# A change to a kernel

A Trainium2 kernel in Tile. Each change is traced through the code before it is run; then its result is given, and at the end why.

## The inputs

From the reference program:

~~~python
D_MODEL = 1024
BATCH = 1
SEQ = 1024
DEPTH = 1
DEC_BATCH = 1
DEC_SEQ = 1024
PAST_LEN = 128
ATT_HEADS = 8
HEAD_DIM = 64
ATT_WIDTH = ATT_HEADS * HEAD_DIM
SSM_WIDTH = D_MODEL - ATT_WIDTH
SSM_GROUP_CH = 16
SSM_GROUPS = SSM_WIDTH // SSM_GROUP_CH
SSM_STATE = 64
MIX_WIDTH = ATT_WIDTH + SSM_WIDTH
IN_COLS = 3 * ATT_WIDTH + SSM_WIDTH
D_FF = 4 * D_MODEL
PLE_DIM = 256
NUM_BUCKETS = 32
REL_MAX_DISTANCE = 1024
DIL_WINDOWS = (128, 512, 2048)
DIL_RATES = (1, 4, 16)
DT_MIN = 0.001
DT_MAX = 0.1
RMS_EPS = 1e-6
NEG_INF = -1e30
kernel_name = 'hybrid_s5_dilated_attention_encoder'
_first_inputs = setup_inputs
_narrow_inputs = setup_inputs
~~~

The reference program's inputs, by name, type and shape:

~~~text
x_prompt: float32 [1, 1024, 1024]
x_sample: float32 [1, 1024, 1024]
p_prompt: float32 [1, 1, 1024, 256]
p_sample: float32 [1, 1, 1024, 256]
rel_bias: float32 [32, 8]
g_mix: float32 [1, 1024]
w_in: float32 [1, 1024, 2048]
ssm_a_re: float32 [1, 2, 32, 64]
ssm_a_im: float32 [1, 2, 32, 64]
ssm_log_dt: float32 [1, 2, 32]
ssm_b_re: float32 [1, 2, 32, 64, 16]
ssm_b_im: float32 [1, 2, 32, 64, 16]
ssm_c_re: float32 [1, 2, 32, 16, 64]
ssm_c_im: float32 [1, 2, 32, 16, 64]
ssm_d: float32 [1, 32, 16]
w_glu: float32 [1, 512, 512]
b_glu: float32 [1, 512]
g_att_out: float32 [1, 512]
g_ssm_out: float32 [1, 512]
w_out: float32 [1, 1024, 1024]
g_mlp: float32 [1, 1024]
w_mlp1: float32 [1, 1024, 4096]
w_mlp2: float32 [1, 4096, 1024]
g_ple: float32 [1, 1024]
w_ple_gate: float32 [1, 1024, 1024]
w_ple_proj: float32 [1, 256, 1024]
g_final: float32 [1024]
~~~

## The kernel

This version passes the check below. Parts that the changes do not touch are left out, as marked.

~~~python
import math
from contextlib import ExitStack
import concourse.bass as bass
import concourse.tile as tile
from concourse import mybir
from concourse._compat import with_exitstack
from concourse.masks import make_identity
F32 = mybir.dt.float32
F32R = mybir.dt.float32r
BF16 = mybir.dt.bfloat16
I32 = mybir.dt.int32
AF = mybir.ActivationFunctionType
ALU = mybir.AluOpType
PSUM = bass.MemoryType.PSUM
P = 128
S = 1024
D = 1024
NG = 32
NCK = 128
NEG = -1e30
def exp_accurate(nc, pool, out, z, n):
    MAGIC = 12582912.0
    k = pool.tile([P, n], F32, tag="ex_k", name="ex_k")
    r = pool.tile([P, n], F32, tag="ex_r", name="ex_r")
    q = pool.tile([P, n], F32, tag="ex_q", name="ex_q")
    ki = pool.tile([P, n], I32, tag="ex_i", name="ex_i")
    v = nc.vector
    v.tensor_scalar(r, z, -87.0, 88.0, op0=ALU.max, op1=ALU.min)
    v.tensor_scalar(k, r, 1.4426950408889634, MAGIC, op0=ALU.mult, op1=ALU.add)
    v.tensor_scalar(k, k, MAGIC, None, op0=ALU.subtract)
    v.scalar_tensor_tensor(r, k, -0.693359375, r, op0=ALU.mult, op1=ALU.add)
    v.scalar_tensor_tensor(r, k, 2.12194440054690583e-4, r, op0=ALU.mult, op1=ALU.add)
    v.tensor_scalar(q, r, 1.0 / 5040.0, None, op0=ALU.mult)
    for c in (1.0 / 720.0, 1.0 / 120.0, 1.0 / 24.0, 1.0 / 6.0, 0.5, 1.0):
        v.scalar_tensor_tensor(q, q, c, r, op0=ALU.add, op1=ALU.mult)
    v.tensor_scalar(k, k, 127.0, 8388608.0, op0=ALU.add, op1=ALU.mult)
    v.tensor_copy(ki, k)
    v.scalar_tensor_tensor(out, q, 1.0, ki.bitcast(F32), op0=ALU.add, op1=ALU.mult)
def cmul(eng, o_re, o_im, a_re, a_im, b_re, b_im, t1, t2):
    eng.tensor_tensor(t1, a_re, b_re, op=ALU.mult)
    eng.tensor_tensor(t2, a_im, b_im, op=ALU.mult)
    eng.tensor_tensor(o_re, t1, t2, op=ALU.subtract)
    eng.tensor_tensor(t1, a_re, b_im, op=ALU.mult)
    eng.tensor_tensor(t2, a_im, b_re, op=ALU.mult)
    eng.tensor_tensor(o_im, t1, t2, op=ALU.add)
def ssm_params(nc, c, pool, ps, ident, a_re, a_im, log_dt, b_re, b_im, c_re, c_im, d, mask16):
    v = nc.vector
    W = NG
    def t(name, shape=None):
        return pool.tile([P] + (shape or [W]), F32, tag=name, name=name)
    def keep(name, shape):
        return c.tile([P] + shape, F32, tag=name, name=name)
# ... lines 53 to 56 left out
    pst = ps.tile([P, 4, P], F32, tag="gp", name="p_ps")
# ... lines 58 to 79 left out
    MAGIC = 12582912.0
    C1, C2, C3 = 6.28125, 0.00193500518798828125, 3.0199159819e-07
    v.tensor_scalar(kk, af, 1.0 / (2.0 * math.pi), MAGIC, op0=ALU.mult, op1=ALU.add)
    v.tensor_scalar(kk, kk, MAGIC, None, op0=ALU.subtract)
    for cc in (C1, C2, C3):
        v.scalar_tensor_tensor(af, kk, -cc, af, op0=ALU.mult, op1=ALU.add)
    PI = 3.1415925
    v.tensor_scalar(af, af, -PI, PI, op0=ALU.max, op1=ALU.min)
    v.scalar_tensor_tensor(kk, af, -1.0, af, op0=ALU.mult, op1=ALU.max)
    v.tensor_scalar(kk, kk, -1.0, math.pi / 2, op0=ALU.mult, op1=ALU.add)
# ... lines 90 to 100 left out
        def b(x):
            return x[:, k:k + 1].to_broadcast([P, k, W])
# ... lines 103 to 113 left out
    v.reciprocal(inv, x1)
    v.tensor_scalar(am1, pw_re[:, 1], -1.0, None, op0=ALU.add)
    v.tensor_tensor(x1, am1, are, op=ALU.mult)
    v.tensor_tensor(x2, pw_im[:, 1], aim, op=ALU.mult)
# ... lines 118 to 138 left out
    def b8(x):
        return x.unsqueeze(2).to_broadcast([P, W, 8])
# ... lines 141 to 157 left out
class Ssm:
    def __init__(self, nc, tabs, pool, ps, pk, ident, b_re, b_im, c_re, c_im, d, mask16, u_scr, y_scr):
        self.nc, self.tabs, self.pool, self.ps, self.pk, self.ident = nc, tabs, pool, ps, pk, ident
        self.io = (b_re, b_im, c_re, c_im, d)
        self.mask16, self.u_scr, self.y_scr = mask16, u_scr, y_scr
        self.st = {}
    def t(self, name, shape, tag=None, bufs=1):
        return self.pool.tile([P] + shape, F32, tag=tag or name, name=name, bufs=bufs)
    def tables(self, b):
        t, g0 = self.t, 4 * b
        low, high = (x[:, :, g0:g0 + 4] for x in self.tabs[0:2])
        ec, es = t("s_ec", [4, 8, 16]), t("s_es", [4, 8, 16])
        y = t("s_y1", [2, 4, 8, 16], "s_r0")
        sh = [P, 4, 8, 16]
        h = [high[:, i].unsqueeze(3).to_broadcast(sh) for i in range(2)]
        w = [low[:, i].unsqueeze(2).to_broadcast(sh) for i in range(2)]
        cmul(self.nc.gpsimd, ec, es, h[0], h[1], w[0], w[1], y[:, 0], y[:, 1])
        self.st["e", b] = tuple(x.rearrange("p g h l -> p g (h l)") for x in (ec, es))
# ... lines 176 to 178 left out
        _, _, _, _, pwt_re, pwt_im, _, fre, fim = self.tabs
# ... lines 180 to 199 left out
    def head(self, b):
        nc, t, v, e, g0 = self.nc, self.t, self.nc.vector, self.nc.gpsimd, 4 * b
        rho = self.tabs[6]
        u, _, wt = self.st["in", b]
        ec, es = self.st["e", b]
        w = t("s_w", [2, 4, P])
        for i in range(2):
            pw = self.ps.tile([P, 4, P], F32, tag="gp", name="s_pw")
# ... lines 208 to 217 left out
        for g in range(0, 4, 2):
            for i, dst in enumerate((bre, bim)):
                pb = self.ps.tile([P, 2, 256], F32, tag="gp", name="s_pb")
# ... lines 221 to 223 left out
        C_, S_ = self.tb(ec), self.tb(es)
# ... lines 225 to 231 left out
        def flat(x):
            return x.rearrange("p a b -> p (a b)")
# ... lines 234 to 246 left out
    def q4(x):
        return x.rearrange("p g (q c) -> p g q c", q=2)
    @staticmethod
    def tb(x):
        return x.unsqueeze(2).to_broadcast([P, 4, 2, NCK])
    def outputs(self, b):
        nc, t, v, g0 = self.nc, self.t, self.nc.vector, 4 * b
        ps, ident = self.pk, self.ident
        _, _, c_re, c_im, d = self.io
        _, _, pv_re, pv_im, _, _, _, _, _ = self.tabs
# ... lines 257 to 265 left out
        pc = ps.tile([P, 4, P], F32, tag="gk", name="s_pc")
# ... lines 267 to 285 left out
        for dr in range(2):
            n = slice(64 * dr, 64 * dr + 64)
            pk = ps.tile([P, 4, P], F32, tag="gk", name="s_pk")
            for g in range(4):
                for x, vx in enumerate((vre, vim)):
                    nc.tensor.matmul(pk[0:16, g], bb[n, x, g],
                                     vx[n, g, 2 * dr:2 * dr + 8].rearrange("p s h -> p (s h)"), start=x == 0, stop=x == 1)
            pks.append(pk[0:16])
        kff = kf[0:16].rearrange("p g a b -> p g (a b)")
        nc.scalar.copy(kff[:, :, 0:128], pks[1])
# ... lines 296 to 301 left out
    def shifts(self, b):
        vre, vim, kf = self.st["out", b]
        tt = self.t("s_t", [4, P])
        for s in range(8):
            self.nc.sync.dma_start(out=tt[16 * s:16 * s + 16],
                                   in_=kf[0:16].rearrange("p g a b -> p g (a b)")[:, :, 16 * (7 - s):16 * (7 - s) + 128])
        self.st["out", b] = (vre, vim, tt)
    def back(self, b):
        e, v = self.nc.gpsimd, self.nc.vector
        ec, es = self.st["e", b]
        sre, bim, t1, sim = self.st["h", b]
        C_, S_, q4 = self.tb(ec), self.tb(es), self.q4
        x = self.t("s_x", [4, 256], "s_r0")
        e.tensor_tensor(q4(t1), q4(sre), C_, op=ALU.mult)
        v.tensor_tensor(q4(bim), q4(sim), C_, op=ALU.mult)
        e.tensor_tensor(q4(x), q4(sim), S_, op=ALU.mult)
        v.tensor_tensor(q4(sre), q4(sre), S_, op=ALU.mult)
        e.tensor_tensor(t1, t1, x, op=ALU.add)
        v.tensor_tensor(bim, bim, sre, op=ALU.subtract)
    def tail(self, b):
# ... lines 322 to 324 left out
        _, bim, t1, _ = self.st["h", b]
        y = t("s_y", [4, 256], "s_t2")
        for g in range(0, 4, 2):
            py = self.ps.tile([P, 2, 256], F32, tag="gp", name="s_py")
# ... lines 329 to 352 left out
def rstd_newton(nc, ss, n_feat, shape, tags, names):
    v = nc.vector
    a, r, q = (pl.tile([P] + shape, F32, tag=tag, name=names + x) for (pl, tag), x in zip(tags, "arq"))
    v.tensor_scalar(a, ss, 1.0 / n_feat, 1e-6, op0=ALU.mult, op1=ALU.add)
    v.tensor_scalar(r.bitcast(I32), a.bitcast(I32), -0.5, 1597463007.0, op0=ALU.mult, op1=ALU.add)
    for _ in range(3):
        if shape == [1]:
            v.scalar_tensor_tensor(q, r, a, r, op0=ALU.mult, op1=ALU.mult)
        else:
            v.tensor_tensor(q, r, r, op=ALU.mult)
            v.tensor_tensor(q, q, a, op=ALU.mult)
# ... lines 364 to 366 left out
class Act:
    def __init__(self, pool, halves=(0, 1)):
        self.pool = pool
        self.hi, self.lo = {}, {}
        for th in halves:
            self.half(th)
    def half(self, th):
        for kq in range(2):
            for d, n in ((self.hi, "h"), (self.lo, "l")):
                d[kq, th] = self.pool.tile([P, 4, 512], F32R, tag="act", name=f"act{n}{kq}{th}")
    def rhs(self, k, th):
        return self.hi[k // 4, th][:, k % 4], self.lo[k // 4, th][:, k % 4]
    def lhs(self, k, T):
        c = slice(P * (T % 4), P * (T % 4) + P)
        return self.hi[k // 4, T // 4][:, k % 4, c], self.lo[k // 4, T // 4][:, k % 4, c]
    def put(self, nc, kq, T, ps):
        c = slice(P * (T % 4), P * (T % 4) + P)
        hi, lo = self.hi[kq, T // 4][:, :, c], self.lo[kq, T // 4][:, :, c]
        nc.scalar.copy(hi, ps)
        return nc.vector.tensor_tensor(lo, ps, hi.bitcast(F32), op=ALU.subtract)
def mm3(nc, out, l, r, first, last):
    nc.tensor.matmul(out, l[0], r[0], start=first, stop=False)
    nc.tensor.matmul(out, l[1], r[0], start=False, stop=False)
    nc.tensor.matmul(out, l[0], r[1], start=False, stop=last)
class Weights:
    def __init__(self, nc, raw, pool, lo_eng):
        self.nc, self.raw, self.pool, self.lo_eng = nc, raw, pool, lo_eng
    def load(self, src, shape, eng=None):
        nc = self.nc
        eng = eng or self.lo_eng
        w = self.raw.tile([P] + shape, F32, tag="raw", name="wraw")
        hi = self.pool.tile([P] + shape, F32R, tag="wh", name="whi")
        lo = self.pool.tile([P] + shape, F32R, tag="wl", name="wlo")
        nc.sync.dma_start(out=w, in_=src)
        nc.scalar.copy(hi, w)
        eng.tensor_tensor(lo, w, hi.bitcast(F32), op=ALU.subtract)
        return hi, lo
    def cols(self, w, c0, nk=8, eng=None):
        return self.load(w[:, c0:c0 + P].rearrange("(k p) c -> p k c", p=P), [nk, P], eng)
    def rows(self, w, k0, c0, width=512):
        return self.load(w[P * k0:P * k0 + 2 * P, c0:c0 + width].rearrange("(k p) c -> p k c", p=P), [2, width])
def tok_rows(ap, T):
    return ap[P * T:P * T + P]
NL = 896
LOAD_AHEAD = 300
FIRST_AHEAD = 2500
FIRST_AT = 7
FINAL_AFTER = 0
U_DVE = (1, 3)
U_AT = {5: [(0, 1)], 3: [(4, 1)], 7: [(4, 0)]}
GLU_END = 4
ATT_AT = 5
GLU_AT = (1,3)
def bias_lines(nc, pool, ps, rel_bias, onehot, maskadd, lines):
    oh = pool.tile([P, NL], F32, name="oh")
    rb = pool.tile([P, P], F32, name="rb")
    ma = pool.tile([8, NL], F32, name="ma")
    ln = pool.tile([8, NL], F32, name="ln")
    nc.sync.dma_start(out=oh, in_=onehot)
    nc.sync.dma_start(out=ma, in_=maskadd)
    nc.vector.memset(rb, 0.0)
    nc.sync.dma_start(out=rb[0:32, 0:8], in_=rel_bias)
    for i in range(2):
        c = slice(448 * i, 448 * i + 448)
        pl = ps.tile([P, 448], F32, tag="gp", name="b_ps")
        nc.tensor.matmul(pl, rb, oh[:, c], start=True, stop=True)
        nc.vector.tensor_tensor(ln[:, c], pl[0:8], ma[:, c], op=ALU.add)
    nc.sync.dma_start(out=lines, in_=ln.unsqueeze(1).to_broadcast([8, P, NL]))
def rstd_rows(nc, small, srcs, n, junks):
    m = len(srcs)
    ss = small.tile([P, m], F32, tag="ss", name="ss")
    for i, src in enumerate(srcs):
        nc.scalar.activation(junks[i], src, AF.Square, accum_out=ss[:, i:i + 1])
    return rstd_newton(nc, ss, n, [m], [(small, "na"), (small, "nr"), (small, "nq")], "n")
def norm_to_act(nc, small, ps, tag, ident, act, T0, srcs, dsts, gbc, nk=8, junks=None):
    r = rstd_rows(nc, small, srcs, nk * P, junks or dsts)
    last = None
    for t, (src, dst) in enumerate(zip(srcs, dsts)):
        nc.vector.scalar_tensor_tensor(dst, src, r[:, t:t + 1], gbc, op0=ALU.mult, op1=ALU.mult)
        for kq in range(nk // 4):
            pt = ps.tile([P, 4, P], F32, tag=tag, name="n_ps")
            for i in range(4):
                k = 4 * kq + i
                nc.tensor.transpose(pt[:, i], dst[:, P * k:P * k + P], ident)
            last = act.put(nc, kq, T0 + t, pt)
    return last
class PhaseA:
    def __init__(self, nc, tc, ctx, early, g_mix, w_in, ident, scr):
        self.nc, self.w_in, self.ident, self.scr = nc, w_in, ident, scr
        self.wraw = early
        def pool(name, bufs, **k):
            return ctx.enter_context(tc.tile_pool(name=name, bufs=bufs, reuse_waits="tile", **k))
        self.actp = pool("Aa", 8)
        self.wp = pool("Aw", 5)
        self.zp = pool("Az", 3)
        self.sm = pool("As", 4)
        self.pg = pool("Ag", 3, space=PSUM)
        self.pp = pool("Agp", 2, space=PSUM)
        self.gbc = early.tile([P, 2, 640], F32, tag="bt", name="gmix", bufs=1).rearrange("p a b -> p (a b)")[:, 0:D]
        self.g_mix = g_mix
        self.last = None
        self.W = Weights(nc, self.wraw, self.wp, nc.vector)
    def norm(self, x, xp, groups=(4, 4), loads=()):
        nc = self.nc
        act = Act(self.actp)
        T = 0
        for gi, n in enumerate(groups):
            xts = []
            for t in range(n):
                xt = xp.tile([P, D], F32, tag="xt", name="xt")
                nc.sync.dma_start(out=xt, in_=tok_rows(x, T + t))
                xts.append(xt)
            if loads:
                loads[gi]()
            junks = [xp.tile([P, D], BF16, tag="junk", name="junk", bufs=1) for _ in range(n)]
            self.last = norm_to_act(nc, self.sm, self.pt, "tp", self.ident, act, T, xts, xts, self.gbc, 8, junks)
            T += n
        return act
    def moved(self, act, store):
        dr = self.scr["act"]
        tiles = [d[kq, th] for th in range(2) for d in (act.hi, act.lo) for kq in range(2)]
        for i, t in enumerate(tiles):
            t = t.bitcast(F32).rearrange("p k c -> p (k c)")
            if store:
                self.nc.sync.dma_start(out=dr[i], in_=t)
            else:
                self.nc.sync.dma_start(out=t, in_=dr[i])
        return act
    def wu(self, f, eng=None):
        return self.W.cols(self.w_in, 1536 + P * f, eng=eng)
    def fm(self, act, th, wb):
        o = self.pg.tile([P, 512], F32, tag="g", name="ag")
        for k in range(8):
            mm3(self.nc, o, (wb[0][:, k], wb[1][:, k]), act.rhs(k, th), k == 0, k == 7)
        return o
    def u(self, s, act, wbs):
        nc, scr = self.nc, self.scr
        for th in range(2):
            for f in range(4):
                o = self.fm(act, th, wbs[f])
                us = self.zp.tile([P, 8, 64], F32, tag="z", name="us")
                nc.scalar.copy(us, o.rearrange("p (c s) -> p s c", s=8))
                for g in range(8):
                    nc.sync.dma_start(out=scr["u"][8 * f + g, :, :, s, 64 * th:64 * th + 64].rearrange("s h c -> h s c"),
                                      in_=us[16 * g:16 * g + 16])
    def wqk(self, pp):
        return [(nm, i, 2 * pp + k, self.W.cols(self.w_in, 512 * i + P * (2 * pp + k)))
                for k in range(2) for i, nm in enumerate(("zq", "zk"))]
    def qk(self, s, act, between):
        nc, scr = self.nc, self.scr
        for pp in range(2):
            ws = self.wqk(pp)
            for th in range(2):
                between(2 * pp + th)
                c = slice(512 * th, 512 * th + 512)
                for nm, i, p, wb in ws:
                    o = self.fm(act, th, wb)
                    z = self.zp.tile([P, 2, 512], F32R, tag="z", name="z")
                    sc = 0.125 if i == 0 else 1.0
                    nc.scalar.activation(z[:, 0], o, AF.Copy, scale=sc)
                    nc.vector.scalar_tensor_tensor(z[:, 1], o, sc, z[:, 0].bitcast(F32), op0=ALU.mult, op1=ALU.subtract)
                    nc.sync.dma_start(out=scr[nm, s, p][:, :, c].rearrange("x p c -> p x c"), in_=z.bitcast(F32))
    def v(self, s, act, between=None):
        nc, scr = self.nc, self.scr
        wbs = [self.W.rows(self.w_in, 2 * i, 1024) for i in range(4)]
        for T in range(8):
            if between and T == 4:
                between()
            o = self.pg.tile([P, 512], F32, tag="g", name="ag")
            for k in range(8):
                wb = wbs[k // 2]
                mm3(nc, o, act.lhs(k, T), (wb[0][:, k % 2], wb[1][:, k % 2]), k == 0, k == 7)
            z = self.zp.tile([P, 2, 512], F32R, tag="z", name="zv")
# ... lines 540 to 548 left out
class PhaseB:
    def __init__(self, nc, tc, ctx, early, ident, scr):
        self.nc, self.tc, self.ident, self.scr = nc, tc, ident, scr
        self.early = early
        def pool(name, bufs, **k):
            return ctx.enter_context(tc.tile_pool(name=name, bufs=bufs, reuse_waits="tile", **k))
# ... lines 555 to 558 left out
        self.ap = pool("Ba", 1)
        self.sm = pool("Bsm", 2)
        self.np = pool("Bn", 5)
        self.ld.append(pool("Bl1", 1))
        self.ps_s = pool("Bps", 2, space=PSUM)
        self.ps_o = pool("Bpo", 1, space=PSUM)
# ... lines 565 to 567 left out
    def pair(self, s, p, n):
        nc, scr, ident = self.nc, self.scr, self.ident
# ... lines 570 to 572 left out
        def first(shape, dt, tag, name):
            if n % 2:
                return ld.tile(shape, dt, tag=name, name=name)
            return self.early.tile(shape, dt, tag=tag, name=name, bufs=3 if tag == "raw" else 1)
        with self.tc.high_priority(offset=FIRST_AHEAD if n == 0 else LOAD_AHEAD):
            for h in range(2):
                t = first([P, S], F32R, "raw", f"q{h}") if h == 0 else ld.tile([P, S], F32R, tag=f"q{h}", name=f"q{h}")
                r = slice(64 * h, 64 * h + 64)
                nc.sync.dma_start(out=t.bitcast(F32), in_=scr["zq", s, p][:, r])
                q.append(t)
                ks = []
                for hl in range(2):
                    t = first([P, S], F32R, "raw", f"k{h}{hl}") if h == 0 else ld.tile([P, S], F32R, tag=f"k{h}{hl}", name=f"k{h}{hl}")
                    nc.sync.dma_start(out=t.bitcast(F32), in_=scr["zk", s, p][hl, r].unsqueeze(0).to_broadcast([2, 64, S]))
                    ks.append(t)
                k.append(ks)
            for hl in range(2):
                zv = scr["zv", s][hl][:, P * p:P * p + P]
                a = ld.tile([P, 4, 2, P], F32R, tag=f"vc{hl}", name=f"vc{hl}")
                for r in range(4):
                    nc.sync.dma_start(out=a[:, r].bitcast(F32),
                                      in_=zv[64:1088].rearrange("(f m r) e -> r m f e", m=P, r=4)[r])
                vc.append(a)
                b = ld.tile([P, 9, P], F32R, tag=f"v64{hl}", name=f"v64{hl}")
                nc.sync.dma_start(out=b.bitcast(F32), in_=zv.rearrange("(j m) e -> m j e", m=P))
                v64.append(b)
            bt = first([P, 2, 640], F32, "bt", "bt")
            lines = scr["lines"]
            for h in range(2):
# ... lines 602 to 604 left out
        sta = self.sm.tile([P, 2, 2, 8], F32, tag="sta", name="sta")
        stb = self.sm.tile([P, 4, 2, 2, 2], F32, tag="stb", name="stb")
        ota = self.op.tile([P, S], F32, tag="ota", name="ota")
        otb = self.op.tile([P, S], F32, tag="otb", name="otb")
        for blk in range(8):
            isA, b = blk < 4, blk % 4
            po = self.ps_o.tile([P, 2, 256], F32, tag="po", name="po")
            for h in range(2):
                pss = self.ps_s.tile([P, 2, 256], F32, tag="ps", name="pss")
                sb = self.sp.tile([P, 2, 256], F32, tag="sb", name="sb")
                for u in range(2):
                    w = slice(0, 256)
                    if isA:
                        i = 2 * b + u
                        w = slice(64 if i == 0 else 0, 192 if i == 7 else 256)
                        ql = q[h][:, P * i:P * i + P]
                        kr = [k[h][hl][:, P * i - 64 + w.start:P * i - 64 + w.stop] for hl in range(2)]
                        bias = bt[:, h, w]
                        nm, dn = sta[:, 0, h, i:i + 1], sta[:, 1, h, i:i + 1]
                    else:
                        ql = q[h][:, 512 * u + b:512 * u + b + 509:4]
                        kr = [k[h][hl][:, b:S:4] for hl in range(2)]
# ... lines 627 to 632 left out
                    if w.stop < 256:
                        v.memset(sb[:, u, w.stop:256], 0.0)
                    v.tensor_tensor_reduce(out=sb[:, u, w], in0=pss[:, u, w], in1=bias, op0=ALU.add, op1=ALU.min,
                                           scale=-1.0, scalar=1e30, accum_out=nm)
                    nc.scalar.activation(sb[:, u, w], sb[:, u, w], AF.Exp, bias=nm, scale=-1.0, accum_out=dn)
                pt = self.ps_t.tile([P, 4, P], F32, tag="pt", name="pt")
                for u in range(2):
                    for kt in range(2):
                        slot = 2 * u + kt if isA else 2 * kt + u
                        nc.tensor.transpose(pt[:, slot], sb[:, u, P * kt:P * kt + P], ident)
                hi = self.ptp.tile([P, 4, P], F32R, tag="pth", name="pth")
                lo = self.ptp.tile([P, 4, P], F32R, tag="ptl", name="ptl")
                nc.scalar.copy(hi, pt)
                v.tensor_tensor(lo, pt, hi.bitcast(F32), op=ALU.subtract)
                out = po[:, h]
                if isA:
                    seq = [([x[:, 2 * b + 1] for x in v64], slice(1, 3), slice(0, 256)),
                           ([x[:, 2 * b] for x in v64], slice(0, 1), slice(0, 128)),
                           ([x[:, 2 * b + 2] for x in v64], slice(3, 4), slice(128, 256))]
                else:
                    seq = [([x[:, b, kt] for x in vc], slice(2 * kt, 2 * kt + 2), slice(0, 256)) for kt in range(2)]
                for n_, (hl, part) in enumerate(((0, hi), (1, hi), (0, lo))):
                    for m_, (vv, sl, oc) in enumerate(seq):
                        nc.tensor.matmul(out[:, oc], vv[hl], part[:, sl].rearrange("p a c -> p (a c)"),
                                         start=n_ + m_ == 0, stop=n_ == 2 and m_ == len(seq) - 1)
            for h in range(2):
                rows = slice(64 * h, 64 * h + 64)
                if isA:
                    nc.scalar.copy(ota[rows, 256 * b:256 * b + 256], po[rows, h])
                else:
                    nc.scalar.copy(otb[rows, b:S:4], po[rows, h])
        sd = scr["st", s, p]
        nc.sync.dma_start(out=sd, in_=stb.rearrange("p r k h f -> p (r k h f)"))
        sx = self.sm.tile([P, 4, 2, 2, 2], F32, tag="sx", name="sx")
        nc.sync.dma_start(out=sx.rearrange("p j k h f -> p j (k h f)"),
                          in_=bass.AP(sd.tensor, sd.offset, [[8, P], [1024, 4], [1, 8]]))
        def tk(x):
            return x.rearrange("p h (f j) -> p j h f", j=4)
        m = self.sm.tile([P, 2, 8], F32, tag="m", name="m")
        ea = self.sm.tile([P, 2, 8], F32, tag="ea", name="ea")
        eb = self.sm.tile([P, 2, 8], F32, tag="eb", name="eb")
        dn = self.sm.tile([P, 2, 8], F32, tag="dn", name="dn")
        v.tensor_tensor(tk(m), tk(sta[:, 0]), sx[:, :, 0], op=ALU.min)
        v.tensor_tensor(ea, m, sta[:, 0], op=ALU.subtract)
        v.tensor_tensor(tk(eb), tk(m), sx[:, :, 0], op=ALU.subtract)
# ... lines 678 to 685 left out
        at = self.ap.tile([P, 8, 2, 64], F32, tag="at", name="at")
        tb = self.ap.tile([P, 4, 2, 64], F32, tag="tb", name="tb")
        for tq in range(2):
            for src, w, dst in ((ota, ea, at[:, 4 * tq:4 * tq + 4]), (otb, eb, tb)):
                if n == 7 and src is otb:
                    px = self.ps_s.tile([P, 4, P], F32, tag="ps", name="px")
                elif n == 7 and tq == 1:
                    px = self.ps_o.tile([P, 4, P], F32, tag="po", name="px")
                else:
                    px = self.ps_x.tile([P, 4, P], F32, tag="px", name="px")
                for i in range(4):
                    T = 4 * tq + i
                    nc.tensor.transpose(px[:, i], src[:, P * T:P * T + P], ident)
                ww = w[:, :, 4 * tq:4 * tq + 4].rearrange("p h t -> p t h").unsqueeze(3).to_broadcast([P, 4, 2, 64])
                v.tensor_tensor(dst, px.rearrange("p t (h e) -> p t h e", h=2), ww, op=ALU.mult)
            (v if n == 7 else nc.gpsimd).tensor_tensor(at[:, 4 * tq:4 * tq + 4], at[:, 4 * tq:4 * tq + 4], tb, op=ALU.add)
        nc.sync.dma_start(out=scr["att", s][:, :, P * p:P * p + P].rearrange("t p e -> p t e"),
                          in_=at.rearrange("p t h e -> p t (h e)"))
class Glu:
    def __init__(self, nc, tc, ctx, io, ident, ones, scr, ps):
        self.nc, self.io, self.ident, self.ones, self.scr, self.ps = nc, io, ident, ones, scr, ps
        def pool(name, bufs, **k):
            return ctx.enter_context(tc.tile_pool(name=name, bufs=bufs, reuse_waits="tile", side="right", **k))
        self.one = pool("G1", 1)
        self.two = pool("G2", 2)
        self.W = Weights(nc, self.two, self.two, nc.gpsimd)
        self.cols = self.one.tile([P, 8], F32, name="cols")
        nc.sync.dma_start(out=self.cols[:, 0:4], in_=io["b_glu"].rearrange("(f p) -> p f", p=P))
        nc.sync.dma_start(out=self.cols[:, 4:8], in_=io["g_ssm_out"].rearrange("(f p) -> p f", p=P))
        nc.vector.tensor_scalar(self.cols, self.cols, 0.5, None, op0=ALU.mult)
    def run(self, s):
        nc, io, scr, cols = self.nc, self.io, self.scr, self.cols
# ... lines 718 to 720 left out
        for f in range(4):
            yt = self.two.tile([P, 8, NCK], F32, tag="yt", name="yt")
            nc.sync.dma_start(out=yt, in_=scr["y"][8 * f:8 * f + 8, :, :, s].rearrange("g h t c -> (g h) t c"))
            g_ = self.one.tile([P, S], F32, tag=f"g{f}", name=f"g{f}")
            z = yt.rearrange("p s c -> p (s c)")
            e = self.one.tile([P, S], F32, tag="ge", name="ge")
# ... lines 727 to 730 left out
            v.scalar_tensor_tensor(g_.rearrange("p (c s) -> p s c", s=8), e.rearrange("p (s c) -> p s c", s=8), 1.0, yt,
                                   op0=ALU.add, op1=ALU.mult)
            gt.append(g_)
        for th in range(2):
            c = slice(512 * th, 512 * th + 512)
            hi = self.one.tile([P, 4, 512], F32R, tag="ghi", name="ghi")
            lo = self.one.tile([P, 4, 512], F32R, tag="glo", name="glo")
# ... lines 738 to 740 left out
            for f in range(4):
                wb = self.W.cols(io["w_glu"], P * f, 4)
                o = self.ps.tile([P, 512], F32, tag="gp", name="glu")
                for k in range(4):
                    mm3(nc, o, (wb[0][:, k], wb[1][:, k]), (hi[:, k], lo[:, k]), k == 0, k == 3)
                sg = self.two.tile([P, 512], F32, tag="sg", name="sg")
                nc.scalar.activation(sg, o, AF.Tanh, bias=cols[:, f:f + 1], scale=0.5)
                v.scalar_tensor_tensor(gt[f][:, c], sg, 1.0, gt[f][:, c], op0=ALU.add, op1=ALU.mult)
            sq = self.one.tile([P, 4, 512], F32, tag="ghi", name="sq")
# ... lines 750 to 752 left out
            o = self.ps.tile([P, 512], F32, tag="gp", name="ssq")
# ... lines 754 to 757 left out
            dg = self.two.tile([P, 4, P], F32, tag="sg", name="dg")
            sh = [P, 4, P]
            v.tensor_tensor(dg, self.ident.unsqueeze(1).to_broadcast(sh), r.unsqueeze(2).to_broadcast(sh), op=ALU.mult)
            r = self.ps.tile([P, 512], F32, tag="gp", name="rows")
# ... lines 762 to 765 left out
class AttNorm:
    def __init__(self, nc, pool, tag, small, ps, ptag, ident, g, io, scr, load=False):
        self.nc, self.pool, self.tag, self.small, self.ps, self.ptag = nc, pool, tag, small, ps, ptag
        self.ident, self.scr, self.g = ident, scr, g
        if load:
            nc.sync.dma_start(out=g, in_=io["g_att_out"].partition_broadcast(P))
    def put(self, nc, kq, T, ps):
        o = self.pool.tile([P, 4, P], F32, tag=self.tag, name="ato")
        nc.scalar.copy(o, ps)
        nc.sync.dma_start(out=self.scr["mixa", self.s][:, :, P * T:P * T + P].rearrange("f p c -> p f c"), in_=o)
    def run(self, s, T0, n):
        nc = self.nc
        self.s = s
        ats = []
        for t in range(n):
            at = self.pool.tile([P, 512], F32, tag=self.tag, name="att")
            nc.sync.dma_start(out=at, in_=self.scr["att", s][T0 + t])
            ats.append(at)
        junk = self.pool.tile([P, 512], F32, tag=self.tag, name="junk")
        norm_to_act(nc, self.small, self.ps, self.ptag, self.ident, self, T0, ats, ats, self.g, 4, [junk] * n)
class Blocks:
    def __init__(self, pool):
        self.pool = pool
        self.b = {}
    def half(self, i):
        for j in range(2):
            self.b[i, j] = self.pool.tile([P, 4, 512], F32, tag="act", name=f"blk{i}{j}")
    def put(self, nc, kq, T, ps):
        return nc.scalar.copy(self.b[T // 4, kq][:, :, P * (T % 4):P * (T % 4) + P], ps)
class PhaseC:
    def __init__(self, nc, tc, ctx, bp, io, ident, scr):
        self.nc, self.tc, self.io, self.ident, self.scr = nc, tc, io, ident, scr
        self.bp = bp
        def pool(name, bufs, **k):
            return ctx.enter_context(tc.tile_pool(name="C" + name, bufs=bufs, reuse_waits="tile", **k))
# ... lines 801 to 806 left out
        self.gp = pool("g", 1)
        self.sm = pool("n", 4)
        self.pm1 = pool("p1", 3, space=PSUM)
        self.pm2 = pool("p2", 5, space=PSUM)
    def gvec(self, src, n):
        g = self.gp.tile([P, D], F32, tag="gbc", name="gbc")
        self.nc.sync.dma_start(out=g[:, 0:n], in_=src.partition_broadcast(P))
        return g[:, 0:n]
    def norm(self, h, gb, a, i):
        a.half(i)
        fts = [self.sp.tile([P, D], F32, tag="s", name="ft") for _ in range(4)]
        junks = [self.gp.tile([P, D], BF16, tag="junk", name="junk") for _ in range(4)]
        norm_to_act(self.nc, self.sm, self.pm1, "m1", self.ident, a, 4 * i, h[4 * i:4 * i + 4], fts, gb, 8, junks)
    def split(self, pool, tag, src, shape, lo_eng):
        hi = pool.tile([P] + shape, F32R, tag=tag[0], name="hi")
        lo = pool.tile([P] + shape, F32R, tag=tag[1], name="lo")
        self.nc.scalar.copy(hi, src)
        lo_eng.tensor_tensor(lo, src, hi.bitcast(F32), op=ALU.subtract)
        return hi, lo
    def product(self, a, b, ts=range(4)):
        nc = self.nc
        banks = {t: self.pm2.tile([P, 512], F32, tag="m2", name="m2") for t in ts}
        a, b = ([x[:, k] for x in y for k in range(x.shape[1])] for y in (a, b))
        nk = len(a)
        for k in range(nk):
            ah, al = self.split(self.ops, ("ah", "al"), a[k], [512], nc.vector)
            bh, bl = self.split(self.ops, ("bh", "bl"), b[k], [512], nc.gpsimd)
            for t in ts:
                c = slice(P * t, P * t + P)
                mm3(nc, banks[t], (ah[:, c], al[:, c]), (bh, bl), k == 0, k == nk - 1)
        return banks
    def strassen(self, A, s1, B, t2, read, end=(range(4),)):
        nc = self.nc
        v, g = nc.vector, nc.gpsimd
        def each(out, x, y):
            for i, (o, p, q) in enumerate(zip(out, x, y)):
                (v if i else g).tensor_tensor(o, p, q, op=ALU.subtract)
        read(1, self.product([A[0, 0]], B[0, 0]))
        each(B[0, 0], B[0, 1], B[0, 0])
        each(t2, B[1, 1], B[0, 0])
        read(2, self.product([A[0, 1]], B[1, 0]))
        v.tensor_tensor(s1, A[1, 0], A[1, 1], op=ALU.add)
        v.tensor_tensor(A[1, 0], A[0, 0], A[1, 0], op=ALU.subtract)
        v.tensor_tensor(A[0, 0], s1, A[0, 0], op=ALU.subtract)
# ... lines 851 to 853 left out
        v.tensor_tensor(A[0, 1], A[0, 1], A[0, 0], op=ALU.subtract)
# ... lines 855 to 860 left out
    def rows(nc, w, r0, pool, tag):
        t = pool.tile([P, 2, D], F32, tag=tag, name="wr_" + tag)
        nc.sync.dma_start(out=t, in_=w[r0:r0 + 2 * P].rearrange("(k p) c -> p k c", p=P))
        return [t[:, :, 512 * l:512 * l + 512] for l in range(2)]
    @classmethod
    def first(cls, nc, bp, io, scr, s):
        A = {}
        for j, nm in enumerate(("mixa", "ssm")):
            A[0, j] = cls.mixed(nc, bp, ("a0", "b0")[j], scr, s, 0, nm)
            u = [cls.rows(nc, io["w_out"], 256 * m, bp, "ba"[m] + "1") for m in range(2)] if j == 0 else u
        return A, {(0, l): [x[l] for x in u] for l in range(2)}
    @staticmethod
    def mixed(nc, pool, tag, scr, s, i, nm):
        t = pool.tile([P, 4, 512], F32, tag=tag, name=f"mix{i}{nm}")
        nc.sync.dma_start(out=t, in_=scr[nm, s][:, :, 512 * i:512 * i + 512].rearrange("f p c -> p f c"))
        return t
    def diff(self):
        return [self.bp.tile([P, 2, 512], F32, tag="t2", name="t2", bufs=2) for _ in range(2)]
    def square_weights(self, w):
        u = {(j, m): self.rows(self.nc, w, 512 * j + 256 * m, *((self.actp, "act") if j == 0 else (self.bp, "ba"[m] + "1")))
             for j in range(2) for m in range(2)}
        return {(j, l): [u[j, m][l] for m in range(2)] for j in range(2) for l in range(2)}, self.diff()
    def extra(self, tag):
        return self.bp.tile([P, 4, 512], F32, tag=tag, name="x_" + tag)
    def into_h(self, h, u2, new, last, half=None):
        nc = self.nc
        v = nc.vector
        def add(T, l, x, eng):
            o = h[T][:, 512 * l:512 * l + 512]
            eng.tensor_tensor(o, o, x, op=ALU.add)
        dst = {1: [(0, 0)], 2: [(0, 0)], 6: [], 5: [(0, 1), (4, 1)], 3: [(0, 1)], 7: [(4, 1), (4, 0)], 4: [(4, 0)]}
        def read(i, banks):
            for t in range(4):
                if i == 1 and new:
                    nc.scalar.copy(u2[:, t], banks[t])
                elif i in (1, 6):
                    v.tensor_tensor(u2[:, t], u2[:, t], banks[t], op=ALU.add)
                for T0, l in dst[i]:
                    add(T0 + t, l, banks[t], v)
            if i in U_AT and last:
                for T0, l in U_AT[i]:
                    for t in range(4):
                        add(T0 + t, l, u2[:, t], v if t in U_DVE else nc.gpsimd)
            if i == 3 and half:
                half()
        return read
    def run(self, s, x, p, y, first=None):
        nc, io, scr, ident = self.nc, self.io, self.scr, self.ident
        v = nc.vector
        pm1 = self.pm1
        A, B = first or self.first(nc, self.bp, io, scr, s)
# ... lines 912 to 917 left out
        for T in range(8):
            ht = self.hp.tile([P, D], F32, tag=f"h{T}", name=f"h{T}")
            nc.sync.dma_start(out=ht, in_=tok_rows(x, T))
            h.append(ht)
        u2 = self.hp.tile([P, 4, 512], F32, tag="u2", name="u2")
        s1 = self.actp.tile([P, 4, 512], F32, tag="act", name="s1")
        gb = self.gvec(io["g_mlp"], D)
        fa = Act(self.actp, ())
        self.strassen(A, s1, B, t2, self.into_h(h, u2, True, True, lambda: self.norm(h, gb, fa, 0)))
        u2 = self.hp.tile([P, 4, 512], F32, tag="u2", name="u2")
        for ch in range(8):
            hid = [self.bp.tile([P, 2, 2, 512], F32, tag=f"a{i}", name=f"hid{i}") for i in range(2)]
            def weights(blk):
                ws = []
                for kq in range(2):
                    w = self.raw.tile([P, 4, P], F32, tag="raw", name="w1")
                    nc.sync.dma_start(out=w, in_=io["w_mlp1"][512 * kq:512 * kq + 512, 512 * ch + P * blk:512 * ch + P * blk + P]
                                      .rearrange("(k p) c -> p k c", p=P))
                    ws.append(self.split(self.wp, ("w", "w"), w, [4, P], nc.gpsimd))
                return ws
            def hidden(blk, th, ws):
                o = pm1.tile([P, 512], F32, tag="m1", name="m1")
                for k in range(8):
                    hi, lo = ws[k // 4]
                    mm3(nc, o, (hi[:, k % 4], lo[:, k % 4]), fa.rhs(k, th), k == 0, k == 7)
                z = hid[th][:, blk // 2, blk % 2]
                nc.scalar.activation(z, o, AF.Relu)
                nc.scalar.activation(z, z, AF.Square)
            for g in range(2):
                if ch == 0 and g == 0:
                    ws = [weights(blk) for blk in range(2)]
                    for th in range(2):
                        if th == 1:
                            self.norm(h, gb, fa, 1)
                        for blk in range(2):
                            hidden(blk, th, ws[blk])
                else:
                    for blk in (2 * g, 2 * g + 1):
                        ws = weights(blk)
# ... lines 957 to 962 left out
            if ch < 7:
                t2 = [self.bp.tile([P, 2, 512], F32, tag="t2", name="t2", bufs=2)]
                s1 = self.sp.tile([P, 2, 512], F32, tag="s", name="s1")
                self.strassen({(i, j): hid[i][:, j] for i in range(2) for j in range(2)}, s1, b, t2,
                              self.into_h(h, u2, ch == 0, ch == 6))
            else:
                pa = {}
                for th in range(2):
                    for k in range(2):
                        pa[th, k] = [self.wp.tile([P, 512], F32R, tag="w", name="pa") for _ in range(2)]
                    for tp in range(2):
                        pp = pm1.tile([P, 2, 2, P], F32, tag="m1", name="pp")
                        for t in range(2):
                            pr = self.raw.tile([P, 256], F32, tag="raw", name="pr")
                            nc.sync.dma_start(out=pr, in_=tok_rows(p, 4 * th + 2 * tp + t))
                            for k in range(2):
                                nc.tensor.transpose(pp[:, k, t], pr[:, P * k:P * k + P], ident)
                        for k in range(2):
                            hi, lo = (x[:, 256 * tp:256 * tp + 256] for x in pa[th, k])
                            src = pp[:, k].rearrange("p t c -> p (t c)")
                            nc.scalar.copy(hi, src)
                            v.tensor_tensor(lo, src, hi.bitcast(F32), op=ALU.subtract)
                wph = self.actp.tile([P, 2, D], F32R, tag="act", name="wph")
                wpl = self.actp.tile([P, 2, D], F32R, tag="act", name="wpl")
                for k in range(2):
                    for l in range(2):
                        c = slice(512 * l, 512 * l + 512)
                        wr = self.raw.tile([P, 512], F32, tag="raw", name="wr")
                        nc.sync.dma_start(out=wr, in_=tok_rows(io["w_ple_proj"], k)[:, c])
                        nc.scalar.copy(wph[:, k, c], wr)
                        nc.gpsimd.tensor_tensor(wpl[:, k, c], wr, wph[:, k, c].bitcast(F32), op=ALU.subtract)
                gb = self.gvec(io["g_ple"], D)
                e = Blocks(self.actp)
                for i in range(2):
                    for l in range(2):
                        banks = self.product([hid[i][:, j] for j in range(2)], b[0, l] + b[1, l])
                        for t in range(4):
                            o = h[4 * i + t][:, 512 * l:512 * l + 512]
                            v.tensor_tensor(o, o, banks[t], op=ALU.add)
                    self.norm(h, gb, e, i)
                    if i == 0:
                        gB, gt2 = self.square_weights(io["w_ple_gate"])
            if s == 0 and ch < 7:
                if ch == 0:
                    N = AttNorm(nc, self.raw, "raw", self.sm, pm1, "m1", ident, self.gvec(io["g_att_out"], 512), io, scr)
# ... lines 1008 to 1011 left out
        g22 = self.actp.tile([P, 4, 512], F32, tag="act", name="g22")
        def final(Ts):
            junks = [self.gp.tile([P, D], BF16, tag="junk", name="junk") for _ in Ts]
            r = rstd_rows(nc, self.sm, [h[T] for T in Ts], D, junks)
            for j, T in enumerate(Ts):
                v.scalar_tensor_tensor(h[T], h[T], r[:, j:j + 1], gf, op0=ALU.mult, op1=ALU.mult)
                nc.sync.dma_start(out=tok_rows(y, T), in_=h[T])
        def gated(i, T, l, pre):
            o2 = pm1.tile([P, 512], F32, tag="m1", name="pj")
            tc_ = slice(P * (T % 4), P * (T % 4) + P)
            c = slice(512 * l, 512 * l + 512)
            for k in range(2):
                hi, lo = pa[T // 4, k]
                mm3(nc, o2, (hi[:, tc_], lo[:, tc_]), (wph[:, k, c], wpl[:, k, c]), k == 0, k == 1)
            sg = self.raw.tile([P, 512], F32, tag="raw", name="sg")
            nc.scalar.activation(sg, pre, AF.Sigmoid)
            v.tensor_tensor(sg, sg, o2, op=ALU.mult)
            (v if i == 4 else nc.gpsimd).tensor_tensor(h[T][:, c], h[T][:, c], sg, op=ALU.add)
        def read(i, banks):
            for t in banks:
# ... lines 1032 to 1039 left out
                if i in (2, 3, 7, 4):
                    pre = self.raw.tile([P, 512], F32, tag="raw", name="pre")
                    v.tensor_tensor(pre, (g2 if i in (2, 4) else g22)[:, t], banks[t], op=ALU.add)
                    gated(i, t if i in (2, 3) else 4 + t, 0 if i in (2, 4) else 1, pre)
            if i == 7:
                with self.tc.high_priority(offset=-FINAL_AFTER):
# ... lines 1046 to 1050 left out
def encoder_kernel(ctx, tc, io, y_prompt, y_sample):
    nc = tc.nc
    c = ctx.enter_context(tc.tile_pool(name="const", bufs=1))
    ident = c.tile([P, P], F32, name="ident")
    make_identity(nc, ident)
    ones = c.tile([P, P], F32, name="ones")
    nc.gpsimd.memset(ones, 1.0)
    m16 = c.tile([16, 16], F32, name="m16")
    scr = {"u": tc.dram_tile([NG, 8, 16, 2, NCK], F32, name="u_scr"),
           "y": tc.dram_tile([NG, 16, 8, 2, NCK], F32, name="y_scr"),
           "act": tc.dram_tile([8, P, 2048], F32, name="act_scr"),
           "lines": tc.dram_tile([8, P, NL], F32, name="lines")}
    for s in range(2):
        scr["zv", s] = tc.dram_tile([2, 1152, 512], F32, name=f"zv{s}")
        scr["att", s] = tc.dram_tile([8, P, 512], F32, name=f"att{s}")
        scr["mixa", s] = tc.dram_tile([4, P, S], F32, name=f"mixa{s}")
        scr["ssm", s] = tc.dram_tile([4, P, S], F32, name=f"ssm{s}")
        for p in range(4):
            scr["st", s, p] = tc.dram_tile([P, 32], F32, name=f"st{s}{p}")
            for nm in ("zq", "zk"):
                scr[nm, s, p] = tc.dram_tile([2, P, S], F32, name=f"{nm}{s}{p}")
    xs, ps_, ys = (io["x_prompt"], io["x_sample"]), (io["p_prompt"], io["p_sample"]), (y_prompt, y_sample)
    ssm_in = [io[n] for n in ("ssm_b_re", "ssm_b_im", "ssm_c_re", "ssm_c_im", "ssm_d")]
    with ExitStack() as ab:
        right = ExitStack()
        keep = right.enter_context(tc.tile_pool(name="keep", bufs=1, side="right"))
        early = ab.enter_context(tc.tile_pool(name="early", bufs=3, reuse_waits="tile"))
        with ExitStack() as as_:
            A = PhaseA(nc, tc, as_, early, io["g_mix"], io["w_in"], ident, scr)
            ps_gp = A.pp
            with tc.tile_pool(name="prep", bufs=1, side="right", reuse_waits="tile") as prep:
                with (tc.tile_pool(name="x", bufs=8, side="right", reuse_waits="tile") as xp,
                      tc.tile_pool(name="Ap", bufs=3, space=PSUM, reuse_waits="tile") as A.pt):
                    wbs = []
                    eng = nc.gpsimd
                    def first():
                        nc.sync.dma_start(out=A.gbc, in_=io["g_mix"].partition_broadcast(P))
                        wbs.append(A.wu(0, eng))
                    act = A.norm(xs[1], xp, (2, 2, 4), (first, lambda: wbs.append(A.wu(1, eng)),
                                                        lambda: wbs.extend((A.wu(2, eng), A.wu(3, eng)))))
                    after = A.last
                    A.moved(act, True)
                    A.u(1, act, wbs)
                    act = A.norm(xs[0], xp)
                    A.u(0, act, [A.wu(f, eng) for f in range(4)])
                nc.sync.dma_start(out=m16, in_=io["m16"])
                hold = ab.enter_context(ExitStack())
                hold.enter_context(tc.issue_after(after.ins if hasattr(after, "ins") else after))
                tabs = ssm_params(nc, keep, prep, ps_gp, ident, io["ssm_a_re"], io["ssm_a_im"], io["ssm_log_dt"],
                                  *ssm_in, m16)
                bias_lines(nc, prep, ps_gp, io["rel_bias"], io["onehot"], io["maskadd"], scr["lines"])
                hold.close()
            ssmp = right.enter_context(tc.tile_pool(name="ssm", bufs=1, side="right", reuse_waits="tile"))
            pk = as_.enter_context(tc.tile_pool(name="Ak", bufs=3, space=PSUM, reuse_waits="tile"))
            M = Ssm(nc, tabs, ssmp, ps_gp, pk, ident, *ssm_in, m16, scr["u"], scr["y"])
            M.step(0)
            A.v(0, act, lambda: M.step(1))
            A.qk(0, act, lambda p: M.step(2 + p) if p < 3 else None)
            act = A.moved(Act(A.actp), False)
            A.qk(1, act, lambda p: M.step(5 + p) if p < 3 else None)
            A.v(1, act)
        right.close()
        with ExitStack() as bs:
            B = PhaseB(nc, tc, bs, early, ident, scr)
            with ExitStack() as gs:
                G = Glu(nc, tc, gs, io, ident, ones, scr, B.ps_g)
                for n in range(GLU_END):
                    B.pair(n // 4, n % 4, n)
                    if n in GLU_AT:
                        G.run(GLU_AT.index(n))
            bp = ctx.enter_context(tc.tile_pool(name="Cb", bufs=1, reuse_waits="tile", side="right"))
            for n in range(GLU_END, 8):
                if n == FIRST_AT:
                    first = PhaseC.first(nc, bp, io, scr, 0)
                if n == ATT_AT:
                    np_ = B.np
                    gatt = np_.tile([P, 512], F32, tag="gatt", name="gatt", bufs=1)
                    N = AttNorm(nc, np_, "an", B.sm, B.ps_x, "px", ident, gatt, io, scr, True)
# ... lines 1129 to 1131 left out
    with ExitStack() as cs:
        C = PhaseC(nc, tc, cs, bp, io, ident, scr)
        for s in range(2):
            C.run(s, xs[s], ps_[s], ys[s], first if s == 0 else None)
_INS = ["x_prompt", "x_sample", "p_prompt", "p_sample", "rel_bias", "g_mix", "w_in", "ssm_a_re", "ssm_a_im",
        "ssm_log_dt", "ssm_b_re", "ssm_b_im", "ssm_c_re", "ssm_c_im", "ssm_d", "w_glu", "b_glu", "g_att_out",
        "g_ssm_out", "w_out", "g_mlp", "w_mlp1", "w_mlp2", "g_ple", "w_ple_gate", "w_ple_proj", "g_final"]
_STEPS = (1, 2, 3, 4, 5, 6, 7, 8, 15, 27, 50, 91, 166, 305, 559)
def _constants():
    import numpy as np
    def bucket(rel):
        return sum(abs(rel) >= t for t in _STEPS) + (16 if rel > 0 else 0)
    onehot = np.zeros((P, NL), np.float32)
    mask = np.full((NL,), NEG, np.float32)
# ... lines 1146 to 1157 left out
def kernel(**inputs):
# ... lines 1159 to 1166 left out
    for name, a in given.items():
        arrays[f"in_{name}_dram"] = a
        ap = nc.dram_tensor(f"in_{name}_dram", a.shape, mybir.dt.from_np(a.dtype), kind="ExternalInput").ap()
        if name.startswith(("x_", "p_")):
            ap = ap[0, 0] if a.ndim == 4 else ap[0]
        elif name not in ("rel_bias", "g_final", "onehot", "maskadd", "m16"):
            ap = ap[0]
        io[name] = ap
    outs = [nc.dram_tensor(f"out_{i}_dram", (1, S, D), F32, kind="ExternalOutput").ap() for i in range(2)]
# ... lines 1176 to 1180 left out
~~~

## The check

Each version is built for the chip and then run in the instruction-level simulator with its race detector on. The run must end, and the outputs must be finite and agree with the reference within bounds. A version can fail by a data race, a semaphore race, a deadlock, NaN or inf, wrong values, a read of memory that it has not written, or a refusal by the build. The simulator fills memory that was never written with NaN and refuses most reads of bytes that still belong to an earlier tile. Tile gives a tile its slot at its first write; tiles of one tag take their slots in the order in which the code first writes them, while other ready work may be reordered; a deadlock over slots is found when the kernel is built.

## Change 1, to the kernel above

~~~diff
--- before.py
+++ after.py
@@ -411,6 +411,7 @@
 LOAD_AHEAD = 300
 FIRST_AHEAD = 2500
 FIRST_AT = 7
+STARTS = (2, 6)
 FINAL_AFTER = 0
 U_DVE = (1, 3)
 U_AT = {5: [(0, 1)], 3: [(4, 1)], 7: [(4, 0)]}
@@ -469,18 +470,19 @@
     def norm(self, x, xp, groups=(4, 4), loads=()):
         nc = self.nc
         act = Act(self.actp)
-        T = 0
+        xts = [xp.tile([P, D], F32, tag="xt", name="xt") for _ in range(8)]
+        ends = [sum(groups[:i + 1]) for i in range(len(groups))]
+        done = 0
         for gi, n in enumerate(groups):
-            xts = []
-            for t in range(n):
-                xt = xp.tile([P, D], F32, tag="xt", name="xt")
-                nc.sync.dma_start(out=xt, in_=tok_rows(x, T + t))
-                xts.append(xt)
-            if loads:
+            T = ends[gi] - n
+            while done < ends[min(gi + (1 if loads else 0), len(groups) - 1)]:
+                nc.sync.dma_start(out=xts[done], in_=tok_rows(x, done))
+                done += 1
+            if gi < len(loads):
                 loads[gi]()
             junks = [xp.tile([P, D], BF16, tag="junk", name="junk", bufs=1) for _ in range(n)]
-            self.last = norm_to_act(nc, self.sm, self.pt, "tp", self.ident, act, T, xts, xts, self.gbc, 8, junks)
-            T += n
+            xt = xts[T:T + n]
+            self.last = norm_to_act(nc, self.sm, self.pt, "tp", self.ident, act, T, xt, xt, self.gbc, 8, junks)
         return act
     def moved(self, act, store):
         dr = self.scr["act"]
@@ -1085,9 +1087,8 @@
                     eng = nc.gpsimd
                     def first():
                         nc.sync.dma_start(out=A.gbc, in_=io["g_mix"].partition_broadcast(P))
-                        wbs.append(A.wu(0, eng))
-                    act = A.norm(xs[1], xp, (2, 2, 4), (first, lambda: wbs.append(A.wu(1, eng)),
-                                                        lambda: wbs.extend((A.wu(2, eng), A.wu(3, eng)))))
+                        wbs.extend((A.wu(0, eng), A.wu(1, eng)))
+                    act = A.norm(xs[1], xp, STARTS, (first, lambda: wbs.extend((A.wu(2, eng), A.wu(3, eng)))))
                     after = A.last
                     A.moved(act, True)
                     A.u(1, act, wbs)
~~~

### Trace

1. Hunks in order.
 - Constants: a new global `STARTS = (2, 6)`.
 - `norm`: all eight `xt` tiles are now named up front; `ends` and `done` drive the row loads; `loads[gi]()` is guarded by `gi < len(loads)`; the group's tiles are `xts[T:T + n]`. This touches tag `xt` (8 bufs), `junk` (1 buf), `ss`/`na`/`nr`/`nq` (4 bufs), `tp` in PSUM and `act`.
 - Build code: the first `norm` call takes groups `(2, 6)` and two load callbacks; `first` now loads weight columns 0 and 1, and the second callback loads 2 and 3. This touches `raw` (3 bufs), `wh` and `wl` (5 bufs), `bt` (1 buf) and the list `wbs`.

2. The load loop for `xs[1]`, run by hand. `ends = [2, 8]`, `done = 0`, `loads` has two entries.
 - gi=0, n=2: `T = 2 - 2 = 0`. The bound is `ends[min(1, 1)] = 8`, so rows 0 to 7 go into `xts[0..7]` and `done` becomes 8. `loads[0]()` runs, and `xt = xts[0:2]`.
 - gi=1, n=6: `T = 8 - 6 = 2`. The bound is again 8, so no DMA is issued. `loads[1]()` runs, and `xt = xts[2:8]`.
 All eight rows are loaded once, and each index matches its `tok_rows(x, done)`.

3. The loop for `xs[0]`, with the defaults `(4, 4)` and `loads=()`. `ends = [4, 8]`.
 - gi=0: `T = 0`, the bound is `ends[min(0, 1)] = 4`, so rows 0 to 3 are loaded. `0 < 0` is false, so the empty tuple is not indexed. `xts[0:4]` is processed.
 - gi=1: `T = 4`, the bound is `ends[1] = 8`, so rows 4 to 7 are loaded and `xts[4:8]` is processed.
 No tile is read before its DMA is written in the code, so no NaN row enters here.

4. Can naming eight tiles at once exhaust the tag? The pool is opened with `bufs=8`, and a slot is taken at the first write, not at `tile()`. In the first call eight DMAs fill eight slots. In the second call the ninth tile is first written by the row 0 DMA, which needs one of the first call's eight tiles released, such as `xts[0]`. Its last accessors are the transposes `nc.tensor.transpose(pt[:, i], dst[...], ident)` for T=0, which do not depend on any `xt` of the second call. First writes keep the order 0 to 7 in both calls. The wait is finite.

5. Does the first group depend on something that sits behind a blocked DMA? Queue order on SP in the code is x0 to x7, then `A.gbc`, then weight columns 0 and 1, later 2 and 3. The first eight find free `xt` slots. The `bt` tile has its only slot and its first user is this one. The first two `raw` tiles find free slots out of three. None of these waits on compute, so group 0 gets its `gbc` and rows.

6. Fourth raw tile: columns 2 takes the third `raw` slot, and columns 3 must wait until one of the three is released, such as columns 0's. The readers of that tile are `nc.scalar.copy(hi, w)` and `eng.tensor_tensor(lo, w, hi.bitcast(F32), ...)` with `eng = nc.gpsimd`. Both need only the columns 0 DMA plus a `wh` and a `wl` slot. Four weights of five slots are in use by then. The ACT copy of columns 0 comes ahead of the squares in code order, so nothing circular arises.

7. Weight order: `first` extends `wbs` with `wu(0)`, `wu(1)`, and the second callback extends it with `wu(2)`, `wu(3)`. `A.u(1, act, wbs)` indexes `wbs[f]` for f=0 to 3, with exactly four entries in the right order. The next list, `[A.wu(f, eng) for f in range(4)]`, brings the fifth to eighth `wh` tiles; the sixth and later wait for `u(1)`'s matmuls, whose code precedes them and which need `act`, earlier weights and a `g` slot in PSUM.

8. Group of six in `norm_to_act`: `m = 6`, so `ss` is `[P, 6]`, 24 bytes against 16 before. SBUF padding of 32 bytes per partition covers both, so the four statistic tags do not grow. `rstd_newton` receives shape `[6]` and takes the `else` branch with `tensor_tensor`; lines 364 to 366 are left out, but that branch is the one that shapes `[2]` and `[4]` take. `accum_out=ss[:, i:i + 1]` writes columns 0 to 5, all before the vector read of `ss`, so no column of the six is unwritten.

9. Junk: six tiles share a single slot. Each is written once by `nc.scalar.activation(junks[i], src, AF.Square, ...)` and never read, so its release follows that one instruction. The next square waits only for the one before it, on ACT. Could the in-place scaling hit a square still reading `src`? The scaling reads `r`, which depends on `ss`, which all six squares write; Tile also tracks the overwrite of `dst` against the read of `src`.

10. Destination columns: `act.put(nc, kq, T0 + t, pt)` with T0=2 and t=0 to 5 gives T=2 to 7. T=2,3 go to half 0 at columns 256 and 384; T=4 to 7 go to half 1 at 0 to 384. With T=0,1 from group 0, every block of all eight `act` tiles is written once. First writes stay in the order of half 0, then half 1. `lo` is computed from `ps` and `hi` in the same call.

11. PSUM: `tp` has three slots; each transpose group fills four 128-column fp32 pieces, 2 KiB, one bank, as its shape `[P, 4, P]` shows. Sixteen tiles per call turn over as before; the copy and subtract that release each slot depend only on that tile and on the `act` slots they write. ACT and VectorE both reading one bank could collide, which the Trainium skill's PSUM page describes, but here `lo` needs `hi`, so the ACT copy finishes first.

12. `after = A.last` is still the final `put` of the first call, T=7, kq=1, returned by `norm_to_act`. `hold` uses it only for instructions traced later, so the added edges point backwards.

13. Weighing. The riskiest new access is the early use of all eight `xt` slots combined with the six-wide group; it closes at `bufs=8` and at the `while done < ends[...]` bounds, which load every row ahead of its read. The arithmetic on each row is unchanged. No fault was found, so a pass is expected; the remaining doubt is the unprinted newton lines and the scheduler's slot handling.

Verdict before the run: it passes the check (chance of passing: 95 in 100).

### Result

The version passed the check.

## Why change 1 passed

A near version read memory that it had not written, or went out of bounds:

~~~text
RuntimeError: Attempt to read data for sbuf tensor gmix_128 (id: 9) accessed memory that's uninitialized
~~~

From that version to this one:

~~~diff
--- before.py
+++ after.py
@@ -412,5 +412,5 @@
 FIRST_AHEAD = 2500
 FIRST_AT = 7
-STARTS = (2, 2, 4)
+STARTS = (2, 6)
 FINAL_AFTER = 0
 U_DVE = (1, 3)
@@ -471,16 +471,17 @@
         nc = self.nc
         act = Act(self.actp)
-        T = 0
+        xts = [xp.tile([P, D], F32, tag="xt", name="xt") for _ in range(8)]
+        ends = [sum(groups[:i + 1]) for i in range(len(groups))]
+        done = 0
         for gi, n in enumerate(groups):
-            xts = []
-            for t in range(n):
-                xt = xp.tile([P, D], F32, tag="xt", name="xt")
-                nc.sync.dma_start(out=xt, in_=tok_rows(x, T + t))
-                xts.append(xt)
-            if loads and loads[gi]:
+            T = ends[gi] - n
+            while done < ends[min(gi + (1 if loads else 0), len(groups) - 1)]:
+                nc.sync.dma_start(out=xts[done], in_=tok_rows(x, done))
+                done += 1
+            if gi < len(loads):
                 loads[gi]()
             junks = [xp.tile([P, D], BF16, tag="junk", name="junk", bufs=1) for _ in range(n)]
-            self.last = norm_to_act(nc, self.sm, self.pt, "tp", self.ident, act, T, xts, xts, self.gbc, 8, junks)
-            T += n
+            xt = xts[T:T + n]
+            self.last = norm_to_act(nc, self.sm, self.pt, "tp", self.ident, act, T, xt, xt, self.gbc, 8, junks)
         return act
     def moved(self, act, store):
@@ -1088,5 +1089,5 @@
                         nc.sync.dma_start(out=A.gbc, in_=io["g_mix"].partition_broadcast(P))
                         wbs.extend((A.wu(0, eng), A.wu(1, eng)))
-                    act = A.norm(xs[1], xp, STARTS, (None, first, lambda: wbs.extend((A.wu(2, eng), A.wu(3, eng)))))
+                    act = A.norm(xs[1], xp, STARTS, (first, lambda: wbs.extend((A.wu(2, eng), A.wu(3, eng)))))
                     after = A.last
                     A.moved(act, True)
~~~

The place most easily broken is the first read of `self.gbc`. The scaling `nc.vector.scalar_tensor_tensor(dst, src, r[:, t:t + 1], gbc, ...)` of group 0 reads it, and its only writer is the DMA in `first()`: `nc.sync.dma_start(out=A.gbc, ...)`. In this version the callbacks are `(first, lambda: ...)`, so at gi=0 `if gi < len(loads): loads[gi]()` runs `first` before `norm_to_act` is traced. The write precedes the read in the code, and Tile orders the pair.

The near version passed `(None, first, lambda: ...)` with `STARTS = (2, 2, 4)` and tested `if loads and loads[gi]`. At gi=0 nothing was called, so group 0's scaling was traced before any write of the gain. Tile orders accesses by the order in which the code makes them, so a later write cannot serve an earlier read. The message names `gmix_128`, the tile named `gmix`, as uninitialized.

The row tiles hold too: with `ends = [2, 8]` the `while` loads all eight rows at gi=0 into the eight `xt` slots; with no loads the bounds are 4 and then 8, ahead of each group's reads.

On a chip. No chip run of this version is shown, and a pass in the simulator leaves that open.

The trace in hindsight. The forecast was right. Step 5 decided it: `first` runs in group 0, and its `A.gbc` load waits on no compute, "so group 0 gets its `gbc` and rows". Steps 2 and 3 close the row loads; recounted, the bounds are 8 and 8, then 4 and 8. Step 13 names the early `xt` use as the riskiest access, whereas the near run failed on the gain tile; step 5 had closed that as well. The pass settles, for the simulator, the doubts about the unprinted newton lines and the slot handling. Step 8 rested partly on left-out lines.

To carry over. When load callbacks are regrouped over loop trips, check that the callback that writes a tile shared by all trips, such as a gain vector, runs in the code before the first read of it.
